# Two-sided SBUF pool layout and a reworked opening of the first FFN: x loads, transposes, square sums and normalisation moved earlier

A Trainium2 kernel in Tile, reviewed for correctness before it was run.

## The reference

~~~python
import math
import jax, jax.numpy as jnp
from jax import lax
import numpy as np
D_MODEL = 2048
BATCH = 1
SEQ = 256
DEPTH = 1
D_MIX = D_MODEL
D_LRU = D_MIX // 2
D_SC = D_MIX - D_LRU
N_LRU_HEADS = 8
LRU_HEAD_DIM = D_LRU // N_LRU_HEADS
N_SC_HEADS = 8
LRU_CONV_WIDTH = 4
SC_CONV_WIDTH = 3
LRU_C = 8.0
D_FF = 5632
FFN_RESIDUAL_SCALE = 0.5
NORM_EPS = 1e-6
D_IN_PROJ = 2 * D_LRU + 3 * D_SC
kernel_name = "hawk_shortconv_macaron_hybrid"
def rms_norm(x, gain):
    xf = x.astype(jnp.float32)
    var = jnp.mean(xf * xf, axis=-1, keepdims=True)
    return (xf * lax.rsqrt(var + NORM_EPS) * gain.astype(jnp.float32)).astype(x.dtype)
def swiglu_ffn(x, w_gate, w_up, w_down):
    return (jax.nn.silu(x @ w_gate) * (x @ w_up)) @ w_down
def causal_depthwise_conv(x, w):
    K = w.shape[0]
    S = x.shape[1]
    xp = jnp.pad(x, ((0, 0), (K - 1, 0), (0, 0)))
    y = xp[:, 0:S] * w[0]
    for k in range(1, K):
        y = y + xp[:, k:k + S] * w[k]
    return y
def _lru_combine(left, right):
    a_l, b_l = left
    a_r, b_r = right
    return a_l * a_r, a_r * b_l + b_r
def rg_lru(x, w_a, b_a, w_i, b_i, lam):
    Bsz, S, W = x.shape
    xh = x.reshape(Bsz, S, N_LRU_HEADS, LRU_HEAD_DIM)
    r = jax.nn.sigmoid(jnp.einsum('bshi,hij->bshj', xh, w_a) + b_a).reshape(Bsz, S, W)
    i = jax.nn.sigmoid(jnp.einsum('bshi,hij->bshj', xh, w_i) + b_i).reshape(Bsz, S, W)
    log_a = -LRU_C * r.astype(jnp.float32) * jax.nn.softplus(-lam.astype(jnp.float32))
    a = jnp.exp(log_a)
    mult = jnp.sqrt(-jnp.expm1(2.0 * log_a))
    u = mult * (i * x).astype(jnp.float32)
    _, h = lax.associative_scan(_lru_combine, (a, u), axis=1)
    return h.astype(x.dtype)
def setup_inputs(seed: int = 0) -> dict:
    key = jax.random.key(seed)
    ks = jax.random.split(key, 32)
    f32 = jnp.float32
    def normal(k, shape, fan_in):
        return jax.random.normal(k, shape, f32) * (fan_in ** -0.5)
    def gain(k, shape):
        return 1.0 + 0.02 * jax.random.normal(k, shape, f32)
    def small(k, shape):
        return 0.01 * jax.random.normal(k, shape, f32)
    L = DEPTH
    a0 = jax.random.uniform(ks[13], (L, D_LRU), f32, 0.9, 0.999) ** (1.0 / LRU_C)
    lru_lambda = jnp.log(a0) - jnp.log1p(-a0)
    return {
        "x": jax.random.normal(ks[0], (BATCH, SEQ, D_MODEL), f32),
        "ffn1_norm": gain(ks[1], (L, D_MODEL)),
        "ffn1_w_gate": normal(ks[2], (L, D_MODEL, D_FF), D_MODEL),
        "ffn1_w_up": normal(ks[3], (L, D_MODEL, D_FF), D_MODEL),
        "ffn1_w_down": normal(ks[4], (L, D_FF, D_MODEL), D_FF),
        "mix_norm": gain(ks[5], (L, D_MODEL)),
        "w_in": normal(ks[6], (L, D_MODEL, D_IN_PROJ), D_MODEL),
        "lru_conv_w": normal(ks[7], (L, LRU_CONV_WIDTH, D_LRU), LRU_CONV_WIDTH),
        "lru_conv_b": small(ks[8], (L, D_LRU)),
        "lru_w_a": normal(ks[9], (L, N_LRU_HEADS, LRU_HEAD_DIM, LRU_HEAD_DIM), LRU_HEAD_DIM),
        "lru_b_a": small(ks[10], (L, N_LRU_HEADS, LRU_HEAD_DIM)),
        "lru_w_i": normal(ks[11], (L, N_LRU_HEADS, LRU_HEAD_DIM, LRU_HEAD_DIM), LRU_HEAD_DIM),
        "lru_b_i": small(ks[12], (L, N_LRU_HEADS, LRU_HEAD_DIM)),
        "lru_lambda": lru_lambda,
        "sc_conv_w": normal(ks[14], (L, SC_CONV_WIDTH, D_SC), SC_CONV_WIDTH),
        "lru_out_norm": gain(ks[15], (L, D_LRU)),
        "sc_out_norm": gain(ks[16], (L, D_SC)),
        "w_out": normal(ks[17], (L, D_MIX, D_MODEL), D_MIX),
        "ffn2_norm": gain(ks[18], (L, D_MODEL)),
        "ffn2_w_gate": normal(ks[19], (L, D_MODEL, D_FF), D_MODEL),
        "ffn2_w_up": normal(ks[20], (L, D_MODEL, D_FF), D_MODEL),
        "ffn2_w_down": normal(ks[21], (L, D_FF, D_MODEL), D_FF),
        "final_norm": gain(ks[22], (D_MODEL,)),
    }
def reference(x, ffn1_norm, ffn1_w_gate, ffn1_w_up, ffn1_w_down, mix_norm, w_in,
              lru_conv_w, lru_conv_b, lru_w_a, lru_b_a, lru_w_i, lru_b_i, lru_lambda,
              sc_conv_w, lru_out_norm, sc_out_norm, w_out,
              ffn2_norm, ffn2_w_gate, ffn2_w_up, ffn2_w_down, final_norm):
    for l in range(DEPTH):
        x = x + FFN_RESIDUAL_SCALE * swiglu_ffn(rms_norm(x, ffn1_norm[l]),
                                                ffn1_w_gate[l], ffn1_w_up[l], ffn1_w_down[l])
        z = rms_norm(x, mix_norm[l]) @ w_in[l]
        o = 0
        lru_x = z[..., o:o + D_LRU]; o += D_LRU
        lru_gate = z[..., o:o + D_LRU]; o += D_LRU
        sc_b = z[..., o:o + D_SC]; o += D_SC
        sc_c = z[..., o:o + D_SC]; o += D_SC
        sc_x = z[..., o:o + D_SC]
        xc = causal_depthwise_conv(lru_x, lru_conv_w[l]) + lru_conv_b[l]
        h = rg_lru(xc, lru_w_a[l], lru_b_a[l], lru_w_i[l], lru_b_i[l], lru_lambda[l])
        y_lru = h * jax.nn.gelu(lru_gate, approximate=True)
        y_sc = sc_b * causal_depthwise_conv(sc_c * sc_x, sc_conv_w[l])
        y = jnp.concatenate([rms_norm(y_lru, lru_out_norm[l]),
                             rms_norm(y_sc, sc_out_norm[l])], axis=-1)
        x = x + y @ w_out[l]
        x = x + FFN_RESIDUAL_SCALE * swiglu_ffn(rms_norm(x, ffn2_norm[l]),
                                                ffn2_w_gate[l], ffn2_w_up[l], ffn2_w_down[l])
    return rms_norm(x, final_norm)
_drawn_inputs = setup_inputs
def setup_inputs(seed=0):
    import zlib
    import numpy as np
    out = dict(_drawn_inputs(seed))
    spreads = {}
    factors = {'ffn1_norm': 4.861,
     'lru_b_a': 49.762,
     'lru_b_i': 30.866,
     'lru_out_norm': 109.378,
     'sc_out_norm': 110.947,
     'ffn2_norm': 27.404,
     'final_norm': 22.639}
    for name, (base, spread) in spreads.items():
        noise = np.random.default_rng([zlib.crc32(name.encode()), seed]).standard_normal(out[name].shape)
        drawn = base * np.exp(spread * noise) if base else spread * noise
        out[name] = __import__('jax').numpy.asarray(drawn.astype(out[name].dtype))
    for name, factor in factors.items():
        out[name] = (out[name] * factor).astype(out[name].dtype)
    return out
~~~

## The kernel before

This version passed the check below.

~~~python
import math
from collections import deque
from contextlib import ExitStack
import concourse.bass as bass
import concourse.tile as tile
from concourse import mybir
from concourse._compat import with_exitstack
from concourse.masks import make_identity
F32 = mybir.dt.float32
F32R = mybir.dt.float32r
AF = mybir.ActivationFunctionType
ALU = mybir.AluOpType
AX = mybir.AxisListType
P = 128
D = 2048
S = 256
FF = 5632
NT = S // P
KD = D // P
KF = FF // P
CW = 512
NC_D = D // CW
UK = 4
NH = 8
EPS = 1e-6
SQRT_FLOOR = 2.0**-114
class Engine:
    pinned = False
    def __init__(self, tc, engine):
        self.tc, self.engine = tc, engine
    def __getattr__(self, name):
        def call(*args, **kwargs):
            ins = getattr(self.engine, name)(*args, **kwargs)
            return self.tc.keep_in_program_order(ins) if Engine.pinned else ins
        return call
@with_exitstack
def hybrid_block(ctx: ExitStack, tc: tile.TileContext, a: dict, out: bass.AP):
    nc = tc.nc
    Engine.pinned = False
    dve, act, pe = (Engine(tc, e) for e in (nc.vector, nc.scalar, nc.tensor))
    x = a["x"][0]
    out = out[0]
    pending = deque()
    owed = [0.0]
    def defer(cost, fn):
        pending.append((cost, fn))
    def flush():
        while pending:
            pending.popleft()[1]()
    def pump(budget):
        owed[0] = min(owed[0], 0.0) + budget
        while pending and owed[0] > 0:
            cost, fn = pending.popleft()
            fn()
            owed[0] -= cost
    const = ctx.enter_context(tc.tile_pool(name="const", bufs=1))
    raws = ctx.enter_context(tc.tile_pool(name="raws", bufs=3))
    splits = ctx.enter_context(tc.tile_pool(name="splits", bufs=2))
    bigs = ctx.enter_context(tc.tile_pool(name="bigs", bufs=10))
    work = ctx.enter_context(tc.tile_pool(name="work", bufs=2))
    psum = ctx.enter_context(tc.tile_pool(name="psum", bufs=8, space=bass.MemoryType.PSUM))
    def bank(name):
        return psum.tile([P, 512], F32, tag="ps", name=name)
    def f32(ap):
        return ap.bitcast(F32)
    xres = const.tile([P, NT, D], F32, name="xres")
    def load_x(c):
        cs = slice(c * CW, (c + 1) * CW)
        nc.sync.dma_start(xres[:, :, cs], x[:, cs].rearrange("(t p) d -> p t d", p=P))
    ident = const.tile([P, P], F32, name="ident")
    make_identity(nc, ident)
    ones = const.tile([P, P], F32, name="ones")
    dve.memset(ones, 1.0)
    vec = {}
    def load_vectors(group, name, engine):
        n = sum(g[2] for g in group)
        rows = const.tile([n, P], F32, name=f"rows_{name}")
        cols = const.tile([P, n], F32, name=f"cols_{name}")
        at = 0
        for key, ap, k in group:
            engine.dma_start(rows[at : at + k, :], ap.rearrange("(r p) -> r p", p=P))
            vec[key] = cols[:, at : at + k]
            at += k
        def turn():
            pv = bank(f"pv_{name}")
            pe.transpose(pv[:, :n], rows, ident[:n, :n])
            dve.tensor_copy(cols, pv[:, :n])
        return turn
    first_turn = load_vectors([("ffn1_norm", a["ffn1_norm"][0], 16)], "first", nc.sync)
    load_x(0)
    first_turn()
    turns = [
        load_vectors(
            [
                ("mix_norm", a["mix_norm"][0], 16),
                ("ffn2_norm", a["ffn2_norm"][0], 16),
                ("lru_lambda", a["lru_lambda"][0], 8),
                ("lru_conv_b", a["lru_conv_b"][0], 8),
                ("lru_b_a", a["lru_b_a"][0].rearrange("h d -> (h d)"), 8),
                ("lru_b_i", a["lru_b_i"][0].rearrange("h d -> (h d)"), 8),
                ("lru_out_norm", a["lru_out_norm"][0], 8),
                ("sc_out_norm", a["sc_out_norm"][0], 8),
            ],
            "many",
            nc.gpsimd,
        ),
        load_vectors(
            [
                ("lru_conv_w", a["lru_conv_w"][0].rearrange("k d -> (k d)"), 32),
                ("sc_conv_w", a["sc_conv_w"][0].rearrange("k d -> (k d)"), 24),
            ],
            "conv",
            nc.gpsimd,
        ),
    ]
    def big(name):
        return bigs.tile([P, UK, 2 * S], F32R, tag="big", name=name)
    extra = []
    turn_of = {"raw": 0, "split": 0, "hold": False}
    def load(src, name, pieces=((0, UK),), loaded=None, kept=False):
        if kept is None and extra and not turn_of["hold"]:
            turn_of["raw"] += 1
            kept = turn_of["raw"] % 5 > 2
        if kept:
            raw = extra[0].tile([P, UK, CW], F32, tag="kept", name=f"raw_{name}", bufs=2)
        else:
            raw = raws.tile([P, UK, CW], F32, tag="raw", name=f"raw_{name}")
        for i, e in pieces:
            nc.sync.dma_start(raw[:, i:e, :], src[i * P : e * P].rearrange("(j p) c -> p j c", p=P))
            if loaded:
                loaded(i)
        return raw
    def parts_of(raw, name, pieces=((0, 2), (2, UK)), split=None):
        pool, bufs = splits, 2
        if extra:
            turn_of["split"] += 1
            if turn_of["split"] % 3 == 0:
                pool, bufs = extra[0], 1
        hi = pool.tile([P, UK, CW], F32R, tag="hi", name=f"hi_{name}", bufs=bufs)
        lo = pool.tile([P, UK, CW], F32R, tag="lo", name=f"lo_{name}", bufs=bufs)
        for i, e in pieces:
            if split:
                split(i)
            act.copy(hi[:, i:e, :], raw[:, i:e, :])
            if split:
                dve.tensor_tensor(lo[:, i:e, :], raw[:, i:e, :], f32(hi[:, i:e, :]), op=ALU.subtract)
        if not split:
            dve.tensor_tensor(lo, raw, f32(hi), op=ALU.subtract)
        return [(hi[:, j, :], lo[:, j, :]) for j in range(UK)]
    def unit(src, name):
        return parts_of(load(src, name, kept=None), name)
    def stationary(tile, t):
        return [(tile[:, j, t * P : (t + 1) * P], tile[:, j, S + t * P : S + (t + 1) * P]) for j in range(UK)]
    def multiply(targets, blk, apart=False):
        more = dict(skip_group_check=True) if apart else {}
        for ps, st, begin, _ in targets:
            for j in range(UK):
                pe.matmul(ps, st[j][0], blk[j][0], start=begin and j == 0, stop=False, **more)
                pe.matmul(ps, st[j][1], blk[j][0], start=False, stop=False, **more)
        for ps, st, _, end in targets:
            for j in range(UK):
                pe.matmul(ps, st[j][0], blk[j][1], start=False, stop=end and j == UK - 1, **more)
    class Norm:
        def __init__(self, name, gain):
            self.name, self.gain = name, gain
            self.xT = [None] * (KD // UK)
            self.ss = work.tile([P, NT, NC_D], F32, tag="ss", name=f"ss_{name}")
        def squares(self, c):
            for t in range(NT):
                junk = work.tile([P, CW], F32, tag="junk", name=f"junk_{self.name}_{c}_{t}", bufs=1)
                act.activation(
                    junk, xres[:, t, c * CW : (c + 1) * CW], AF.Square, accum_out=self.ss[:, t, c : c + 1]
                )
        def turn(self, ks, plain=None):
            for k in ks:
                pt = bank(f"pt_{self.name}_{k}")[:, :S]
                for t in range(NT):
                    pe.transpose(pt[:, t * P : (t + 1) * P], xres[:, t, k * P : (k + 1) * P], ident)
                g = self.gain[:, k : k + 1]
                if k % UK == 0:
                    self.xT[k // UK] = big(f"xT_{self.name}_{k // UK}")
                xT = self.xT[k // UK][:, k % UK, :]
                hi, lo = xT[:, :S], xT[:, S:]
                act.activation(hi, pt, AF.Copy, scale=g)
                if plain:
                    for t in range(NT):
                        act.activation(plain[t][:, k % UK, :], pt[:, t * P : (t + 1) * P], AF.Copy, scale=g)
                dve.scalar_tensor_tensor(lo, pt, g, f32(hi), op0=ALU.mult, op1=ALU.subtract)
        def later(self, c):
            defer(1.6, lambda: self.turn(range(4 * c, 4 * c + 4)))
            defer(0.1, lambda: self.squares(c))
        def factor(self):
            tot = work.tile([P, NT], F32, tag="tot", name=f"tot_{self.name}")
            dve.reduce_sum(tot, self.ss, axis=AX.X)
            self.r = inv_sqrt(tot, D, self.name)
        def rows(self):
            pb = bank(f"pb_{self.name}")
            for t in range(NT):
                dg = work.tile([P, P], F32, tag="diag", name=f"diag_{self.name}_{t}")
                dve.tensor_scalar(dg, ident, self.r[:, t : t + 1], None, op0=ALU.mult)
                pe.matmul(pb[:, t * P : (t + 1) * P], ones, dg, start=True, stop=True)
            self.bc = work.tile([P, S], F32, tag="bc", name=f"bc_{self.name}")
            dve.tensor_copy(self.bc, pb[:, :S])
    def inv_sqrt(tot, n, name, w=NT):
        def t(tag):
            return work.tile([P, w], F32, tag=f"{tag}{w}", name=f"{tag}_{name}")
        v, s, y, q, r = (t(tag) for tag in "vsyqr")
        dve.tensor_scalar(v, tot, 1.0 / n, EPS, op0=ALU.mult, op1=ALU.add)
        act.activation(s, v, AF.Sqrt)
        dve.reciprocal(y, s)
        dve.tensor_tensor(q, y, y, op=ALU.mult)
        dve.tensor_tensor(q, q, v, op=ALU.mult)
        dve.tensor_scalar(q, q, -0.5, 1.5, op0=ALU.mult, op1=ALU.add)
        dve.tensor_tensor(r, y, q, op=ALU.mult)
        return r
    def columns(w, c0, xT, name):
        ps = [bank(f"ps_{name}_{f}") for f in range(4)]
        for u in range(KD // UK):
            blk = unit(w[u * UK * P : (u + 1) * UK * P, c0 : c0 + CW], f"{name}_{u}")
            for part in range(2):
                for j in range(UK):
                    x = xT[u][:, j, :]
                    for f in range(4):
                        wf = blk[j][part][:, f * P : (f + 1) * P]
                        if part == 0:
                            pe.matmul(ps[f], wf, x, start=u == 0 and j == 0, stop=False)
                        else:
                            end = u == KD // UK - 1 and j == UK - 1
                            pe.matmul(ps[f][:, :S], wf, x[:, :S], start=False, stop=end)
            pump(1.5)
        return ps
    def product(w, c, us, y, name, stagger=False, between=None):
        ps = [bank(f"ps_{name}_{t}") for t in range(NT)]
        cs = slice(c * CW, (c + 1) * CW)
        late = []
        for i, u in enumerate(us):
            blk = unit(w[u * UK * P : (u + 1) * UK * P, cs], f"{name}_{u}")
            begin, end = i == 0, i == len(us) - 1
            if stagger and i >= len(us) - 2:
                late.append((u, blk, begin, end))
            else:
                multiply([(ps[t], stationary(y(u), t), begin, end) for t in range(NT)], blk)
            if between:
                between(i)
            pump(1.5)
        for t in range(NT):
            for u, blk, begin, end in late:
                multiply([(ps[t], stationary(y(u), t), begin, end)], blk)
        return ps
    def seven_of(sf, x0, x1, v, spare, parts):
        a11, a12, a21, a22 = v[0, 0], v[0, 1], v[1, 0], v[1, 1]
        parts = iter(parts)
        def split(i, q):
            hi, lo = next(parts)
            act.copy(hi, q)
            dve.tensor_tensor(lo, q, f32(hi), op=ALU.subtract)
            sf[i] = [(hi[:, j, :], lo[:, j, :]) for j in range(UK)]
        sf.update({0: stationary(x0, 0), 1: stationary(x1, 0), 3: stationary(x1, 1)})
        dve.tensor_tensor(spare, a21, a22, op=ALU.add)
        split(4, spare)
        def rest():
            dve.tensor_tensor(a21, a11, a21, op=ALU.subtract)
            dve.tensor_tensor(a11, spare, a11, op=ALU.subtract)
            split(5, a11)
            split(6, a21)
            dve.tensor_tensor(a12, a12, a11, op=ALU.subtract)
            split(2, a12)
        return rest
    def quad(tile):
        return tile.rearrange("p (j c) -> p j c", j=UK)
    def seven(w, rows, cols, sf, xs, name, keep, done, between=None):
        a, c, e, d = (bank(f"ps_{name}_{n}") for n in "aced")
        def get(u, n, kept=False):
            src = w[u * UK * P : (u + 1) * UK * P, cols[n] : cols[n] + CW]
            return load(src, f"{name}_{u}{n}", kept=kept)
        (r0, r1), two = rows, len(xs) > 1
        w11, w12 = get(r0, 0, True), get(r0, 1, True)
        b2, w22 = get(xs[0][0], 1), get(r1, 1)
        b3 = get(xs[1][0], 1) if two else None
        a2, w21 = get(xs[0][0], 0), get(r1, 0)
        a3 = get(xs[1][0], 0) if two else None
        def snap(ps, n):
            s = keep(f"{n}_{name}")
            act.copy(s, ps)
            return s
        def product_of(i, raw, ps, begin=False, end=True):
            multiply([(ps, sf[i], begin, end)], parts_of(raw, f"{name}_p{i}"), True)
        def usual(i, raw, n, *targets):
            blk = parts_of(raw, f"{name}_x{i}{n}")
            multiply([(ps, stationary(xs[i][1], t), b, z) for ps, t, b, z in targets], blk, True)
        product_of(0, w11, a, True)
        s1 = snap(a, "s1")
        dve.tensor_tensor(w11, w12, w11, op=ALU.subtract)
        product_of(4, w11, c, True)
        s5 = snap(c, "s5")
        if between:
            between(0)
        usual(0, b2, 1, (e, 1, True, not two), (c, 0, False, False))
        if between:
            between(1)
        dve.tensor_tensor(w11, w22, w11, op=ALU.subtract)
        product_of(5, w11, a)
        u2 = snap(a, "u2")
        if between:
            between(2)
        if two:
            usual(1, b3, 1, (e, 1, False, True), (c, 0, False, False))
        dve.tensor_tensor(w12, w22, w12, op=ALU.subtract)
        product_of(6, w12, a)
        u3 = snap(a, "u3")
        done(1, 1, e, [u3, s5])
        product_of(2, w22, c)
        done(0, 1, c, [u2])
        usual(0, a2, 0, (d, 0, True, False), (a, 1, False, False))
        dve.tensor_tensor(w11, w21, w11, op=ALU.subtract)
        product_of(3, w11, a, end=not two)
        if two:
            usual(1, a3, 0, (a, 1, False, True), (d, 0, False, False))
        done(1, 0, a, [])
        product_of(1, w21, d)
        done(0, 0, d, [s1])
    def ffn(tag, norm, after, opening=False):
        with tc.tile_pool(name=f"ffn{tag}", bufs=1) as fp:
            extra.append(fp)
            turn_of["hold"] = True
            wg, wu, wd = (a[f"ffn{tag}_w_{s}"][0] for s in ("gate", "up", "down"))
            def keep(name, dt=F32):
                return fp.tile([P, CW], dt, tag="keep", name=name, bufs=13)
            hidden = {}
            turned = {}
            waiting = []
            def turn_hidden(u, t, h, again):
                if u not in hidden:
                    hidden[u] = big(f"h{tag}_{u}")
                pt = bank(f"ph{tag}_{u}_{t}")
                for j in range(UK):
                    pe.transpose(pt[:, j * P : (j + 1) * P], h[:, j * P : (j + 1) * P], ident)
                pt = pt.rearrange("p (j c) -> p j c", j=UK)
                hi = hidden[u][:, :, t * P : (t + 1) * P]
                lo = hidden[u][:, :, S + t * P : S + (t + 1) * P]
                act.copy(hi, pt)
                dve.tensor_tensor(lo, pt, f32(hi), op=ALU.subtract)
                if again:
                    act.copy(quad(h), pt)
                    turned[u, t] = quad(h)
            def settle():
                while waiting:
                    turn_hidden(*waiting.pop(0))
            units, vs, sf = [], {}, {}
            def room(u):
                for t in range(NT):
                    vs[t, u] = quad(keep(f"v{tag}_{u}_{t}"))
                return {t: vs[t, u] for t in range(NT)}
            def plain(u):
                x = f32(norm.xT[u])
                for t, v in room(u).items():
                    dve.tensor_tensor(
                        v, x[:, :, t * P : (t + 1) * P], x[:, :, S + t * P : S + (t + 1) * P], op=ALU.add
                    )
            def normalise(u):
                if u == len(units):
                    units.append(big(f"x{tag}_{u}"))
                for t in range(NT):
                    hi, lo = (slice(o + t * P, o + (t + 1) * P) for o in (0, S))
                    v = vs[t, u]
                    dve.tensor_tensor(v, v, norm.bc[:, hi].unsqueeze(1).to_broadcast([P, UK, P]), op=ALU.mult)
                    act.copy(units[u][:, :, hi], v)
                    dve.tensor_tensor(units[u][:, :, lo], v, f32(units[u][:, :, hi]), op=ALU.subtract)
            def sums():
                if not left:
                    pair = [big(f"xs{tag}_{i}") for i in range(2)]
                    halves = [(b[:, :, o : o + P], b[:, :, o + P : o + S]) for b in pair for o in (0, S)]
                    left.append(seven_of(sf, units[0], units[1], vs, quad(keep(f"spare{tag}")), halves))
                else:
                    left.pop()()
            left = []
            if opening:
                follow = {
                    (0, "u"): [lambda: plain(0)],
                    (1, "u"): [flush, lambda: plain(1)],
                    (2, "g"): [norm.rows, lambda: normalise(0)],
                    (2, "u"): [lambda: normalise(1), sums],
                    (3, "g"): [lambda: normalise(2)],
                }
            else:
                follow = {
                    (0, "g"): [flush],
                    (0, "u"): [norm.factor, lambda: plain(0)],
                    (1, "g"): [norm.rows, lambda: plain(1), lambda: normalise(0)],
                    (1, "u"): [lambda: normalise(1), sums, lambda: plain(2)],
                    (2, "g"): [lambda: normalise(2), lambda: plain(3)],
                }
            ps = {(m, t): bank(f"ps_{m}{tag}_0_{t}") for m in "gu" for t in range(NT)}
            Engine.pinned = opening
            for u in range(KD // UK):
                for m, w in (("g", wg), ("u", wu)):
                    n = f"{m}{tag}_0_{u}"
                    src = w[u * UK * P : (u + 1) * UK * P, :CW]
                    if opening and (u, m) == (0, "g"):
                        pieces = ((0, 1), (1, 2), (2, 4))
                        raw = load(src, n, pieces, lambda i: load_x(1) if i == 1 else None)
                        blk = parts_of(raw, n, pieces, lambda i: norm.turn((i,) if i < 2 else (2, 3)))
                        for j in range(UK):
                            for t in range(NT):
                                yh, yl = stationary(norm.xT[u], t)[j]
                                pe.matmul(ps[m, t], yh, blk[j][0], start=j == 0, stop=False)
                                pe.matmul(ps[m, t], yl, blk[j][0], start=False, stop=False)
                                pe.matmul(ps[m, t], yh, blk[j][1], start=False, stop=False)
                        continue
                    raw = load(src, n)
                    if opening and u < 2 and m == "u":
                        load_x(u + 2)
                    blk = parts_of(raw, n, ((0, 2), (2, 4)), (lambda i: None) if opening else None)
                    if opening and u < 3 and m == ("u" if u < 2 else "g"):
                        if u == 2:
                            norm.squares(3)
                            norm.factor()
                        norm.turn(range(4 * u + 4, 4 * u + 8), room(u + 1) if u else None)
                        for c in ((0, 1), (2,), ())[u]:
                            norm.squares(c)
                    multiply([(ps[m, t], stationary(norm.xT[u], t), u == 0, u == 3) for t in range(NT)], blk)
                    pump(1.5)
                    if (u, m) == (1, "u"):
                        Engine.pinned = False
                    for fn in follow.get((u, m), ()):
                        fn()
            units.append(big(f"x{tag}_3"))
            xs = list(enumerate(units))[2:]
            for t in range(NT):
                sg = keep(f"sg{tag}_0_{t}")
                act.activation(sg, ps["g", t], AF.Silu, scale=norm.r[:, t : t + 1])
                dve.scalar_tensor_tensor(sg, ps["u", t], norm.r[:, t : t + 1], sg, op0=ALU.mult, op1=ALU.mult)
                waiting.append((0, t, sg, False))
            turn_of["hold"] = False
            def down(last):
                us = sorted(set(hidden) | {w[0] for w in waiting})
                m, n = us[-2:]
                def update(c, t, *parts):
                    xr = xres[:, t, c * CW : (c + 1) * CW]
                    for p in parts:
                        dve.scalar_tensor_tensor(xr, p, 0.5, xr, op0=ALU.mult, op1=ALU.add)
                    if last:
                        after(c, t)
                for c in (0, 3):
                    end = last and tag == 2 and c == NC_D - 1
                    ps = product(
                        wd, c, us[:-2] + [n, m], hidden.get, f"d{tag}_{m}_{c}", end,
                        (lambda i: settle()) if c == 0 else None,
                    )
                    Engine.pinned = end
                    for t in range(NT):
                        update(c, t, ps[t])
                    if c == 0:
                        sh = {}
                        seven_of(
                            sh, hidden[m], hidden[n],
                            {(t, i): turned[u, t] for t in range(NT) for i, u in ((0, m), (1, n))},
                            quad(keep(f"hspare{tag}_{m}")),
                            [[quad(keep(f"hs{tag}_{m}_{i}_{z}", F32R)) for z in range(2)] for i in range(4)],
                        )()
                        got = {}
                        def add(t, b, ps, tiles):
                            got[t, b] = [ps] + tiles
                            if (0, b) in got and (1, b) in got:
                                for i in range(NT):
                                    update(2 - b, i, *got[i, b])
                        if tag == 1 and m == 5:
                            prepare()
                        seven(wd, (m, n), (2 * CW, CW), sh, [(u, hidden[u]) for u in us[:-2]], f"d{tag}_{m}", keep, add)
                hidden.clear()
                turned.clear()
            for s in range(5):
                cs = (CW + 2 * s * CW, 2 * CW + 2 * s * CW)
                sg = {}
                def total(ps, tiles):
                    for p in tiles[1:]:
                        dve.tensor_tensor(tiles[0], tiles[0], p, op=ALU.add)
                    if not tiles:
                        return ps
                    dve.tensor_tensor(tiles[0], ps, tiles[0], op=ALU.add)
                    return tiles[0]
                def gate(t, n, ps, tiles):
                    g = total(ps, tiles)
                    sg[t, n] = tiles[0] if tiles else keep(f"z{tag}_{s}")
                    act.activation(sg[t, n], g, AF.Silu)
                def up(t, n, ps, tiles):
                    dve.tensor_tensor(sg[t, n], total(ps, tiles), sg[t, n], op=ALU.mult)
                    if (t, n) == (1, 0):
                        settle()
                    waiting.append((1 + 2 * s + n, t, sg[t, n], s % 2 == 0))
                def meanwhile(i):
                    if i == 1:
                        settle()
                    elif s == 0:
                        (sums, lambda: normalise(3))[i // 2]()
                seven(wg, (0, 1), cs, sf, xs, f"g{tag}_{s}", keep, gate, meanwhile)
                seven(wu, (0, 1), cs, sf, xs, f"u{tag}_{s}", keep, up)
                if s % 2 == 0:
                    down(s == 4)
            extra.clear()
    def small(name):
        return const.tile([P, NH], F32, name=name)
    sp2, hba, hbi = small("sp2"), small("hba"), small("hbi")
    def prepare():
        for t in turns:
            t()
        lam = vec["lru_lambda"]
        m, e, den, sr, s2, pl = (small(f"lam_{n}") for n in ("abs", "exp", "den", "s", "s2", "poly"))
        act.activation(m, lam, AF.Abs)
        act.activation(e, m, AF.Exp, scale=-1.0)
        dve.tensor_scalar(den, e, 2.0, None, op0=ALU.add)
        dve.reciprocal(den, den)
        dve.tensor_tensor(sr, e, den, op=ALU.mult)
        dve.tensor_tensor(s2, sr, sr, op=ALU.mult)
        dve.tensor_scalar(pl, s2, 2.0 / 17, None, op0=ALU.mult)
        for d in (15, 13, 11, 9, 7, 5, 3):
            dve.scalar_tensor_tensor(pl, pl, 2.0 / d, s2, op0=ALU.add, op1=ALU.mult)
        dve.scalar_tensor_tensor(pl, pl, 2.0, sr, op0=ALU.add, op1=ALU.mult)
        dve.tensor_scalar(sp2, lam, -2.0, 0.0, op0=ALU.mult, op1=ALU.max)
        dve.scalar_tensor_tensor(sp2, pl, 2.0, sp2, op0=ALU.mult, op1=ALU.add)
        dve.tensor_scalar(hba, vec["lru_b_a"], 0.5, None, op0=ALU.mult)
        dve.tensor_scalar(hbi, vec["lru_b_i"], 0.5, None, op0=ALU.mult)
    n1 = Norm("n1", vec["ffn1_norm"])
    held = {}
    def to_mixer(c, t):
        if t == 0:
            if c == 0:
                held["nm"] = Norm("nm", vec["mix_norm"])
        else:
            held["nm"].later(c)
    ffn(1, n1, to_mixer, True)
    nm = held["nm"]
    with tc.tile_pool(name="mixer", bufs=1) as mp, tc.tile_pool(name="mixw", bufs=2) as mw:
        wgate = {}
        def gate_weights(key, src):
            raw = raws.tile([P, NH, P], F32, tag="raw", name=f"rawgate_{key}")
            nc.sync.dma_start(raw, src.rearrange("h i j -> i h j"))
            both = bigs.tile([P, 2, NH, P], F32R, tag="big", name=f"gate_{key}")
            hi, lo = both[:, 0], both[:, 1]
            act.copy(hi, raw)
            dve.tensor_tensor(lo, raw, f32(hi), op=ALU.subtract)
            wgate[key] = (hi, lo)
        yT = []
        acc = mp.tile([P, 2, S], F32, name="acc")
        bc2 = mp.tile([P, S], F32, name="bc2")
        w_in = a["w_in"][0]
        cw, scw = vec["lru_conv_w"], vec["sc_conv_w"]
        zx, gv, hs, vs, ds, ts, cc, ys, xcs = ({} for _ in range(9))
        def tmp(tag, name, w=S, dt=F32, bufs=2):
            return mw.tile([P, w], dt, tag=tag, name=f"{tag}_{name}", bufs=bufs)
        def halves(ps, name):
            b = tmp("half", name, bufs=4)
            act.copy(b, ps[:, S:])
            return b
        def conv_lru(q):
            z = zx.pop(q)
            xc = tmp("xc", q, bufs=3)
            act.activation(
                xc, z[:, :S], AF.Identity, scale=cw[:, q : q + 1], bias=vec["lru_conv_b"][:, q : q + 1]
            )
            for kk in range(1, 4):
                w1 = cw[:, 8 * kk + q : 8 * kk + q + 1]
                dve.scalar_tensor_tensor(xc, z[:, kk : kk + S], w1, xc, op0=ALU.mult, op1=ALU.add)
            xcs[q] = xc
        def gates(q):
            xc = xcs.pop(q)
            xs = tmp("xs", q, 2 * S, F32R)
            act.copy(xs[:, :S], xc)
            dve.tensor_tensor(xs[:, S:], xc, f32(xs[:, :S]), op=ALU.subtract)
            th = {}
            for g, hb in (("a", hba), ("i", hbi)):
                hi, lo = wgate[g]
                pg = bank(f"pgate_{g}_{q}")
                pe.matmul(pg[:, :S], hi[:, q, :], xs[:, :S], start=True, stop=False)
                pe.matmul(pg[:, :S], hi[:, q, :], xs[:, S:], start=False, stop=False)
                pe.matmul(pg[:, :S], lo[:, q, :], xs[:, :S], start=False, stop=True)
                th[g] = tmp(f"th{g}", q, bufs=1)
                act.activation(th[g], pg[:, :S], AF.Tanh, bias=hb[:, q : q + 1], scale=0.5)
            T = hs[q]
            sp = sp2[:, q : q + 1]
            act.activation(T, th["a"], AF.Tanh, bias=sp, scale=sp)
            v = vs[q // 4][:, (q % 4) * S : (q % 4 + 1) * S]
            dve.scalar_tensor_tensor(v, th["i"], 1.0, xc, op0=ALU.add, op1=ALU.mult)
        def roots(half):
            T = ts[half]
            d = tmp("d", half, 4 * S, bufs=1)
            dve.tensor_scalar(d, T, 1.0, None, op0=ALU.add)
            dve.tensor_scalar(T, T, SQRT_FLOOR, None, op0=ALU.max)
            act.activation(T, T, AF.Sqrt)
            ds[half] = d
        def inverse(q):
            d = ds[q // 4][:, (q % 4) * S : (q % 4 + 1) * S]
            dve.reciprocal(d, d)
        def drive(half):
            T, v, d = ts[half], vs[half], ds[half]
            dve.tensor_tensor(v, v, d, op=ALU.mult)
            dve.tensor_tensor(v, v, T, op=ALU.mult)
            dve.tensor_scalar(d, d, 2.0, -1.0, op0=ALU.mult, op1=ALU.add)
        def scan(q):
            o = slice((q % 4) * S, (q % 4 + 1) * S)
            d, v = ds[q // 4][:, o], vs[q // 4][:, o]
            dve.tensor_tensor_scan(hs[q], d, v, 0.0, op0=ALU.mult, op1=ALU.add)
        def finish(y, k, gain, grp, first):
            sq = tmp("ysq", k)
            act.activation(sq, y, AF.Square)
            ac = acc[:, grp, :]
            if first:
                dve.tensor_copy(ac, sq)
            else:
                dve.tensor_tensor(ac, ac, sq, op=ALU.add)
            hi, lo = yT[k // UK][:, k % UK, :S], yT[k // UK][:, k % UK, S:]
            act.activation(hi, y, AF.Copy, scale=gain)
            dve.scalar_tensor_tensor(lo, y, gain, f32(hi), op0=ALU.mult, op1=ALU.subtract)
        def gelu(q):
            g = gv.pop(q)
            g2 = tmp("g2", q)
            act.activation(g2, g, AF.Square)
            act.activation(g2, g2, AF.Copy, scale=0.044715, bias=1.0)
            dve.tensor_tensor(g2, g2, g, op=ALU.mult)
            act.activation(g2, g2, AF.Tanh, scale=math.sqrt(2.0 / math.pi))
            dve.scalar_tensor_tensor(g2, g2, 1.0, g, op0=ALU.add, op1=ALU.mult)
            dve.scalar_tensor_tensor(g2, g2, 0.5, hs.pop(q), op0=ALU.mult, op1=ALU.mult)
            finish(g2, q, vec["lru_out_norm"][:, q : q + 1], 0, q == 0)
        def conv_short(q):
            z = cc.pop(q)
            dve.tensor_tensor(z[:, 2:], z[:, 2:], bc2, op=ALU.mult)
            y = tmp("y", q, bufs=8)
            act.activation(y, z[:, :S], AF.Copy, scale=scw[:, q : q + 1])
            for kk in range(1, 3):
                w1 = scw[:, 8 * kk + q : 8 * kk + q + 1]
                dve.scalar_tensor_tensor(y, z[:, kk : kk + S], w1, y, op0=ALU.mult, op1=ALU.add)
            dve.tensor_tensor(y, y, bc, op=ALU.mult)
            ys[q] = y
        def lru_x(ps, half):
            qs = range(4 * half, 4 * half + 4)
            for f, q in enumerate(qs):
                z = tmp("zx", q, S + 3, bufs=4)
                nc.gpsimd.memset(z[:, :3], 0.0)
                b = halves(ps[f], f"x{q}")
                dve.tensor_tensor(b, ps[f][:, :S], b, op=ALU.add)
                dve.tensor_tensor(z[:, 3:], b, bc, op=ALU.mult)
                zx[q] = z
            ts[half] = tmp("T", half, 4 * S)
            vs[half] = tmp("v", half, 4 * S, bufs=1)
            for q in qs:
                hs[q] = ts[half][:, (q % 4) * S : (q % 4 + 1) * S]
                defer(1.2, lambda q=q: conv_lru(q))
                defer(0.8, lambda q=q: gates(q))
            defer(1.2, lambda: roots(half))
            for q in qs:
                defer(1.7, lambda q=q: inverse(q))
            defer(2.8, lambda: drive(half))
            for q in qs:
                defer(0.6, lambda q=q: scan(q))
        def lru_gate(ps, half):
            for f in range(4):
                q = 4 * half + f
                g = tmp("g", q, bufs=4)
                b = halves(ps[f], f"g{q}")
                dve.tensor_tensor(g, ps[f][:, :S], b, op=ALU.add)
                dve.tensor_tensor(g, g, bc, op=ALU.mult)
                gv[q] = g
                defer(1.9, lambda q=q: gelu(q))
        def sc_c(ps, half):
            for f in range(4):
                q = 4 * half + f
                c = tmp("cc", q, S + 2, bufs=5)
                nc.gpsimd.memset(c[:, :2], 0.0)
                act.copy(c[:, 2:], ps[f][:, S:])
                dve.tensor_tensor(c[:, 2:], ps[f][:, :S], c[:, 2:], op=ALU.add)
                cc[q] = c
        def sc_x(ps, half):
            for f in range(4):
                q = 4 * half + f
                c = cc[q][:, 2:]
                b = halves(ps[f], f"sx{q}")
                dve.tensor_tensor(b, ps[f][:, :S], b, op=ALU.add)
                dve.tensor_tensor(c, b, c, op=ALU.mult)
                defer(1.5, lambda q=q: conv_short(q))
        def sc_b(ps, half):
            if any(4 * half + f not in ys for f in range(4)):
                flush()
            for f in range(4):
                q = 4 * half + f
                y = ys.pop(q)
                b = halves(ps[f], f"b{q}")
                dve.tensor_tensor(b, ps[f][:, :S], b, op=ALU.add)
                dve.tensor_tensor(y, b, y, op=ALU.mult)
                defer(0.8, lambda q=q, y=y: finish(y, NH + q, vec["sc_out_norm"][:, q : q + 1], 1, q == 0))
        order = [
            (lru_x, 0, 0), (lru_x, 0, 1), (sc_c, 3, 0), (lru_gate, 1, 0), (sc_x, 4, 0),
            (lru_gate, 1, 1), (sc_c, 3, 1), (sc_x, 4, 1), (sc_b, 2, 0), (sc_b, 2, 1),
        ]
        for i, (use, part, half) in enumerate(order):
            ps = columns(w_in, part * (D // 2) + half * CW, nm.xT, f"in_{part}_{half}")
            if i == 0:
                flush()
                nm.factor()
                nm.rows()
                bc = nm.bc
                dve.tensor_tensor(bc2, bc, bc, op=ALU.mult)
                gate_weights("a", a["lru_w_a"][0])
                gate_weights("i", a["lru_w_i"][0])
                yT += [big(f"yT_{u}") for u in range(KD // UK)]
            use(ps, half)
        n2 = Norm("n2", vec["ffn2_norm"])
        w_out = a["w_out"][0]
        rs = []
        for c in range(NC_D):
            cs = slice(c * CW, (c + 1) * CW)
            for g in range(2):
                if c == 0 and g == 1:
                    flush()
                ps = product(w_out, c, (2 * g, 2 * g + 1), yT.__getitem__, f"o{c}_{g}")
                if c == 0:
                    pst = bank(f"pst_{g}")
                    for t in range(NT):
                        pe.matmul(
                            pst[:, t : t + 1], acc[:, g, t * P : (t + 1) * P], ones[:, :1], start=True, stop=True
                        )
                    tot = work.tile([P, NT], F32, tag="tot", name=f"tot_y{g}")
                    dve.tensor_copy(tot, pst[:, :NT])
                    rs.append(inv_sqrt(tot, D // 2, f"y{g}"))
                for t in range(NT):
                    xr = xres[:, t, cs]
                    dve.scalar_tensor_tensor(xr, ps[t], rs[g][:, t : t + 1], xr, op0=ALU.mult, op1=ALU.add)
            n2.later(c)
    fss = const.tile([P, NT, NC_D], F32, name="fss")
    ov = out.rearrange("(t p) d -> p t d", p=P)
    def last(c, t):
        if c == 0 and t == 0:
            held["fin"] = bigs.tile([P, D], F32, tag="big", name="fin")
            nc.scalar.dma_start(held["fin"], a["final_norm"].partition_broadcast(P))
        fin = held["fin"]
        cs = slice(c * CW, (c + 1) * CW)
        xr = xres[:, t, cs]
        part = fss[:, t, c : c + 1]
        junk = work.tile([P, CW], F32, tag="junk", name=f"junk_f_{c}_{t}", bufs=1)
        act.activation(junk, xr, AF.Square, accum_out=part)
        def single(tag):
            return work.tile([P, 1], F32, tag=tag, name=f"{tag}_{t}")
        if c < NC_D - 1:
            dve.scalar_tensor_tensor(xr, xr, -0.5, fin[:, cs], op0=ALU.mult, op1=ALU.mult)
            if c == NC_D - 2:
                pre = held[t] = single("pre")
                dve.reduce_sum(pre, fss[:, t, : c + 1], axis=AX.X)
                dve.tensor_scalar(pre, pre, 1.0 / D, EPS, op0=ALU.mult, op1=ALU.add)
                if t == 0:
                    lastgain = fin[:, D - CW :]
                    dve.tensor_scalar(lastgain, lastgain, -0.5, None, op0=ALU.mult)
                act.activation(single("root"), pre, AF.Sqrt)
            return
        v, y, q, r = (single(f"f{n}") for n in "vyqr")
        act.activation(y, part, AF.Sqrt, bias=held[t], scale=1.0 / D)
        dve.reciprocal(y, y)
        dve.scalar_tensor_tensor(v, part, 1.0 / D, held[t], op0=ALU.mult, op1=ALU.add)
        dve.scalar_tensor_tensor(q, v, y, y, op0=ALU.mult, op1=ALU.mult)
        dve.scalar_tensor_tensor(r, q, -3.0, y, op0=ALU.add, op1=ALU.mult)
        for engine, begin, end in ((act, 0, 256), (dve, 1536, 2048), (act, 256, 768), (dve, 768, 1536)):
            o = slice(begin, end)
            xo = xres[:, t, o]
            if begin == D - CW:
                dve.scalar_tensor_tensor(xo, xo, r, fin[:, o], op0=ALU.mult, op1=ALU.mult)
            elif engine is act:
                act.activation(xo, xo, AF.Copy, scale=r)
            else:
                dve.tensor_scalar(xo, xo, r, None, op0=ALU.mult)
            nc.sync.dma_start(ov[:, t, o], xo)
    ffn(2, n2, last)
_INS = [
    "x", "ffn1_norm", "ffn1_w_gate", "ffn1_w_up", "ffn1_w_down", "mix_norm", "w_in",
    "lru_conv_w", "lru_conv_b", "lru_w_a", "lru_b_a", "lru_w_i", "lru_b_i", "lru_lambda",
    "sc_conv_w", "lru_out_norm", "sc_out_norm", "w_out",
    "ffn2_norm", "ffn2_w_gate", "ffn2_w_up", "ffn2_w_down", "final_norm",
]
def kernel(**inputs):
    import numpy as _np
    import concourse.bacc as _bacc
    import concourse.tile as _tile
    from concourse import mybir as _mybir
    from concourse.bass_utils import run_bass_kernel_spmd as _run
    nc = _bacc.Bacc("TRN2", target_bir_lowering=False, num_devices=1, dynamic_dma_scratch_size=2048)
    arrays, args = {}, {}
    for name in _INS:
        v = _np.ascontiguousarray(inputs[name])
        arrays[f"in_{name}_dram"] = v
        args[name] = nc.dram_tensor(
            f"in_{name}_dram", v.shape, _mybir.dt.from_np(v.dtype), kind="ExternalInput"
        ).ap()
    o = nc.dram_tensor("out_0_dram", (1, S, D), F32, kind="ExternalOutput").ap()
    with _tile.TileContext(nc) as tc:
        hybrid_block(tc, args, o)
    r = _run(nc, [arrays], core_ids=[0])
    return r.results[0]["out_0_dram"]
~~~

## The change

The change places the pools on two sides of SBUF and gives the residual stream `xres` its own pool. It shortens the start of the kernel by first loading only the 128 columns of x that the first transpose needs, with the rest interleaved with the weight loads. Transposes now sit between the high and low matmuls of a block through a `middle` hook. The norm factor, the normalised units and the seven-product sums are brought forward so that they are ready before the first `seven` call.

~~~diff
--- before.py
+++ after.py
@@ -52,26 +52,29 @@
         while pending and owed[0] > 0:
             cost, fn = pending.popleft()
             fn()
             owed[0] -= cost
-    const = ctx.enter_context(tc.tile_pool(name="const", bufs=1))
-    raws = ctx.enter_context(tc.tile_pool(name="raws", bufs=3))
-    splits = ctx.enter_context(tc.tile_pool(name="splits", bufs=2))
-    bigs = ctx.enter_context(tc.tile_pool(name="bigs", bufs=10))
-    work = ctx.enter_context(tc.tile_pool(name="work", bufs=2))
+    const = ctx.enter_context(tc.tile_pool(name="const", bufs=1, side="left"))
+    splits = ctx.enter_context(tc.tile_pool(name="splits", bufs=2, side="left"))
+    bigs = ctx.enter_context(tc.tile_pool(name="bigs", bufs=10, side="left"))
+    stream = ctx.enter_context(tc.tile_pool(name="stream", bufs=1, side="right"))
+    raws = ctx.enter_context(tc.tile_pool(name="raws", bufs=3, side="right"))
+    work = ctx.enter_context(tc.tile_pool(name="work", bufs=2, side="right"))
     psum = ctx.enter_context(tc.tile_pool(name="psum", bufs=8, space=bass.MemoryType.PSUM))
     def bank(name):
         return psum.tile([P, 512], F32, tag="ps", name=name)
     def f32(ap):
         return ap.bitcast(F32)
-    xres = const.tile([P, NT, D], F32, name="xres")
-    def load_x(c):
-        cs = slice(c * CW, (c + 1) * CW)
+    xres = stream.tile([P, NT, D], F32, name="xres")
+    def load_x(c, begin=0, end=CW):
+        cs = slice(c * CW + begin, c * CW + end)
         nc.sync.dma_start(xres[:, :, cs], x[:, cs].rearrange("(t p) d -> p t d", p=P))
     ident = const.tile([P, P], F32, name="ident")
     make_identity(nc, ident)
     ones = const.tile([P, P], F32, name="ones")
     dve.memset(ones, 1.0)
+    early = const.tile([P, 1], F32, name="early")
+    act.activation(early, ones[:, :1], AF.Copy, scale=1.0)
     vec = {}
     def load_vectors(group, name, engine):
         n = sum(g[2] for g in group)
         rows = const.tile([n, P], F32, name=f"rows_{name}")
@@ -85,10 +88,10 @@
             pv = bank(f"pv_{name}")
             pe.transpose(pv[:, :n], rows, ident[:n, :n])
             dve.tensor_copy(cols, pv[:, :n])
         return turn
+    load_x(0, 0, P)
     first_turn = load_vectors([("ffn1_norm", a["ffn1_norm"][0], 16)], "first", nc.sync)
-    load_x(0)
     first_turn()
     turns = [
         load_vectors(
             [
@@ -150,14 +153,16 @@
     def unit(src, name):
         return parts_of(load(src, name, kept=None), name)
     def stationary(tile, t):
         return [(tile[:, j, t * P : (t + 1) * P], tile[:, j, S + t * P : S + (t + 1) * P]) for j in range(UK)]
-    def multiply(targets, blk, apart=False):
+    def multiply(targets, blk, apart=False, middle=None):
         more = dict(skip_group_check=True) if apart else {}
         for ps, st, begin, _ in targets:
             for j in range(UK):
                 pe.matmul(ps, st[j][0], blk[j][0], start=begin and j == 0, stop=False, **more)
                 pe.matmul(ps, st[j][1], blk[j][0], start=False, stop=False, **more)
+        if middle:
+            middle()
         for ps, st, _, end in targets:
             for j in range(UK):
                 pe.matmul(ps, st[j][0], blk[j][1], start=False, stop=end and j == UK - 1, **more)
     class Norm:
@@ -319,9 +324,9 @@
         done(1, 0, a, [])
         product_of(1, w21, d)
         done(0, 0, d, [s1])
     def ffn(tag, norm, after, opening=False):
-        with tc.tile_pool(name=f"ffn{tag}", bufs=1) as fp:
+        with tc.tile_pool(name=f"ffn{tag}", bufs=1, side="left") as fp:
             extra.append(fp)
             turn_of["hold"] = True
             wg, wu, wd = (a[f"ffn{tag}_w_{s}"][0] for s in ("gate", "up", "down"))
             def keep(name, dt=F32):
@@ -376,12 +381,14 @@
             left = []
             if opening:
                 follow = {
                     (0, "u"): [lambda: plain(0)],
-                    (1, "u"): [flush, lambda: plain(1)],
-                    (2, "g"): [norm.rows, lambda: normalise(0)],
-                    (2, "u"): [lambda: normalise(1), sums],
-                    (3, "g"): [lambda: normalise(2)],
+                    (1, "g"): [lambda: plain(1)],
+                    (1, "u"): [flush, norm.rows, lambda: normalise(0), lambda: plain(2)],
+                    (2, "g"): [lambda: normalise(1), sums],
+                    (2, "u"): [lambda: normalise(2)],
+                    (3, "g"): [sums],
+                    (3, "u"): [lambda: normalise(3)],
                 }
             else:
                 follow = {
                     (0, "g"): [flush],
@@ -397,9 +404,9 @@
                     n = f"{m}{tag}_0_{u}"
                     src = w[u * UK * P : (u + 1) * UK * P, :CW]
                     if opening and (u, m) == (0, "g"):
                         pieces = ((0, 1), (1, 2), (2, 4))
-                        raw = load(src, n, pieces, lambda i: load_x(1) if i == 1 else None)
+                        raw = load(src, n, pieces, lambda i: load_x(0, P) if i == 0 else None)
                         blk = parts_of(raw, n, pieces, lambda i: norm.turn((i,) if i < 2 else (2, 3)))
                         for j in range(UK):
                             for t in range(NT):
                                 yh, yl = stationary(norm.xT[u], t)[j]
@@ -407,25 +414,31 @@
                                 pe.matmul(ps[m, t], yl, blk[j][0], start=False, stop=False)
                                 pe.matmul(ps[m, t], yh, blk[j][1], start=False, stop=False)
                         continue
                     raw = load(src, n)
-                    if opening and u < 2 and m == "u":
-                        load_x(u + 2)
+                    if opening and u + (m == "u") < 4 and u < 2:
+                        load_x(u + (m == "u") + (u > 0))
                     blk = parts_of(raw, n, ((0, 2), (2, 4)), (lambda i: None) if opening else None)
-                    if opening and u < 3 and m == ("u" if u < 2 else "g"):
-                        if u == 2:
-                            norm.squares(3)
+                    middle = None
+                    if opening:
+                        middle = {
+                            (0, "u"): lambda: norm.turn(range(4, 8)),
+                            (1, "u"): lambda: norm.turn(range(8, 12)),
+                            (2, "g"): lambda: norm.turn(range(12, 16), room(3)),
+                        }.get((u, m))
+                        for c in {(0, "u"): (0,), (1, "g"): (1, 2, 3)}.get((u, m), ()):
+                            norm.squares(c)
+                        if (u, m) == (1, "g"):
                             norm.factor()
-                        norm.turn(range(4 * u + 4, 4 * u + 8), room(u + 1) if u else None)
-                        for c in ((0, 1), (2,), ())[u]:
-                            norm.squares(c)
-                    multiply([(ps[m, t], stationary(norm.xT[u], t), u == 0, u == 3) for t in range(NT)], blk)
+                    targets = [(ps[m, t], stationary(norm.xT[u], t), u == 0, u == 3) for t in range(NT)]
+                    multiply(targets, blk, middle=middle)
                     pump(1.5)
                     if (u, m) == (1, "u"):
                         Engine.pinned = False
                     for fn in follow.get((u, m), ()):
                         fn()
-            units.append(big(f"x{tag}_3"))
+            if len(units) < 4:
+                units.append(big(f"x{tag}_3"))
             xs = list(enumerate(units))[2:]
             for t in range(NT):
                 sg = keep(f"sg{tag}_0_{t}")
                 act.activation(sg, ps["g", t], AF.Silu, scale=norm.r[:, t : t + 1])
@@ -490,9 +503,9 @@
                     waiting.append((1 + 2 * s + n, t, sg[t, n], s % 2 == 0))
                 def meanwhile(i):
                     if i == 1:
                         settle()
-                    elif s == 0:
+                    elif s == 0 and not opening:
                         (sums, lambda: normalise(3))[i // 2]()
                 seven(wg, (0, 1), cs, sf, xs, f"g{tag}_{s}", keep, gate, meanwhile)
                 seven(wu, (0, 1), cs, sf, xs, f"u{tag}_{s}", keep, up)
                 if s % 2 == 0:
@@ -529,9 +542,9 @@
         else:
             held["nm"].later(c)
     ffn(1, n1, to_mixer, True)
     nm = held["nm"]
-    with tc.tile_pool(name="mixer", bufs=1) as mp, tc.tile_pool(name="mixw", bufs=2) as mw:
+    with tc.tile_pool(name="mixer", bufs=1, side="left") as mp, tc.tile_pool(name="mixw", bufs=2, side="left") as mw:
         wgate = {}
         def gate_weights(key, src):
             raw = raws.tile([P, NH, P], F32, tag="raw", name=f"rawgate_{key}")
             nc.sync.dma_start(raw, src.rearrange("h i j -> i h j"))
~~~

## The check

The check is the build for the chip, then a run in the instruction-level simulator with its race detector on. The run must end, and the outputs must be finite and agree with the reference within bounds. The ways it can end:

A. it passes
B. a data race: two accesses to the same memory (SBUF, PSUM or DRAM) that nothing orders, a PSUM bank conflict among them
C. a semaphore race: a wait that different increments can meet, or an increment or clear that is not ordered with a wait and can change what the wait sees
D. deadlock or hang: instructions wait on each other for ever, whether the build finds the cycle, the simulator stops, or the run times out
E. NaN or inf turns up in an output or on the way
F. wrong values: finite, but they differ from the reference by more than the check allows
G. a read of memory that was never written or still holds another tile's data, or an access out of bounds
H. the build refuses the kernel: no space, an operand or instruction that the hardware rules do not allow, or a check of the builder such as low-precision accumulation
I. the chip stops the program with an error

## The review, before the run

**Order of x loads against readers (highest risk).** `xres` is filled only by `load_x`, so each reader in the opening needs its chunk issued earlier in the code.

- Before the loop: `load_x(0, 0, P)` writes columns 0–127.
- (0,"g"): `load_x(0, P) if i == 0` writes 128–511. The branch ends in `continue`, so nothing else loads here.
- (0,"u"): `load_x(u + (m == "u") + (u > 0))` is `load_x(0+1+0)`, chunk 1.
- (1,"g"): `load_x(1+0+1)`, chunk 2.
- (1,"u"): `load_x(1+1+1)`, chunk 3, columns 1536–2047.

The transposes agree with this. `turn(range(4, 8))` runs at (0,"u"), `range(8, 12)` at (1,"u") and `range(12, 16)` at (2,"g"), each with its chunk already issued.

The square sums do not agree. `{(0, "u"): (0,), (1, "g"): (1, 2, 3)}` makes (1,"g") call `squares(1)`, `squares(2)` and `squares(3)`. Chunk 3 is first issued one trip later, at (1,"u").

So `act.activation(junk, xres[:, t, c * CW : (c + 1) * CW], AF.Square, ...)` with c = 3 reads `xres[:, t, 1536:2048]` for t = 0 and 1 with no writer before it. The scheduler cannot repair this. Dependencies follow code order, so the later DMA becomes a write after read and must wait for the bad read. `Engine.pinned` is also still true there.

The previous version called `squares(3)` at (2,"g"), after `load_x(3)` at (1,"u"), which was sound.

`xres` is the first tile of its pool and is never recycled, so those bytes were never written and hold the simulator's NaN fill. If the run continued, `ss[:, t, 3]` would be NaN. `factor()` would pass it to `norm.r`, `rows()` to `norm.bc`, and every later value would be lost.

**SBUF space.** Per partition:
- bigs 80 KiB, splits 32, raws 24, `xres` 16.
- ffn pool 16 + 16 + 26 = 58 KiB.
- const about 3.5 KiB, work about 6 KiB.

The sum is near 219.5 KiB of 224, beside a DMA scratch setting of 2048 bytes. Only `early` is new. The mixer pools come to about 57 KiB, below the ffn pool they replace. Splitting sides keeps the sum and the nesting order.

**`big` slots (10).** xT 0–3, x1_0–x1_3 and two `xs` tiles make exactly ten before any release is needed. `if len(units) < 4` avoids a second x1_3, because `normalise(3)` at (3,"u") already appends it. No slot cycle.

**`keep` slots (13).** Eight v tiles, one spare and two `sg` give eleven before `seven`. The v tiles of units 2 and 3 now come free earlier than before.

**PSUM.** The four gate/up banks stay open. The pt and pb banks rotate through the other four, the pt banks emptied by ScalarE and VectorE, the pb bank by VectorE. `middle` puts transposes between matmuls of an open group but in other banks, so no start flag clears a live sum.

**Pinned order.** PE runs high matmuls, transposes, then low matmuls. The evacuations wait on earlier PE work, VectorE's also on the `hi` that ScalarE writes before it. No cycle found.

**Normalisation sequence.** `factor` at (1,"g") precedes `norm.rows` and `normalise(0)` at (1,"u"). `plain(2)` follows `turn(range(8, 12))`. `room(3)` is called inside its lambda, before `normalise(3)`. The first `sums` builds sf[4] and the second pops `rest`. `meanwhile` skips both when `opening`. These are consistent.

**Races and semaphores.** Tile generates all waits, and no manual synchronisation was added. `early` is written from `ones` after its memset and never read.

**Least trust:** the `(1, "g"): (1, 2, 3)` entry against the `load_x` expression above it. The first bad event is a read of never-written SBUF. The remaining doubt is whether the tool reports it as that or as the NaN it produces.

A 2%, B 1%, C 0.5%, D 2%, E 34%, F 1%, G 57%, H 2%, I 0.5%

Forecast: G

## The result

The version read memory that it had not written, or went out of bounds.

~~~text
RuntimeError: Attempt to read data for sbuf tensor xres_76 (id: 6) accessed memory that's uninitialized
~~~

## The repair

A later version passed the same check. Against the failing version:

~~~diff
--- before.py
+++ after.py
@@ -415,8 +415,9 @@
                                 pe.matmul(ps[m, t], yh, blk[j][1], start=False, stop=False)
                         continue
                     raw = load(src, n)
-                    if opening and u + (m == "u") < 4 and u < 2:
-                        load_x(u + (m == "u") + (u > 0))
+                    if opening:
+                        for c in {(0, "u"): (1,), (1, "g"): (2, 3)}.get((u, m), ()):
+                            load_x(c)
                     blk = parts_of(raw, n, ((0, 2), (2, 4)), (lambda i: None) if opening else None)
                     middle = None
                     if opening:
~~~

## Why

**The fault.** Two tables in the opening of the first FFN disagree about chunk 3 of x, which is columns 1536 to 2047 of `xres`. One decides when a chunk is loaded, the other when its squares are summed.

The load side is `load_x(u + (m == "u") + (u > 0))`, under a condition that holds for u = 0 and 1. The (0,"g") trip leaves by `continue` before reaching it, so the calls work out as follows:

- Before the loop: `load_x(0, 0, P)` writes columns 0 to 127.
- (0,"g"): `load_x(0, P)` writes columns 128 to 511.
- (0,"u"): 0 + 1 + 0 gives chunk 1.
- (1,"g"): 1 + 0 + 1 gives chunk 2.
- (1,"u"): 1 + 1 + 1 gives chunk 3.

The use side is `{(0, "u"): (0,), (1, "g"): (1, 2, 3)}`. In trip (1,"g") it calls `squares(1)`, `squares(2)` and `squares(3)`, and then `norm.factor()`. Chunks 1 and 2 have been issued by then. Chunk 3 is issued only in the next trip.

**How the message arises.** `squares(3)` issues `act.activation` with `AF.Square` on `xres[:, t, c * CW : (c + 1) * CW]` with c = 3. No earlier instruction writes those bytes.

Dependencies are taken from code order. The read therefore has no producer to wait for, and the DMA of chunk 3 follows it only as a write after a read. `xres` is the sole tile of the pool `stream` and has one slot, so the bytes had never been written. The simulator refused the read and named `xres_76`.

The other readers are covered. `norm.turn` reads chunk 0 in (0,"g"), chunk 1 in (0,"u"), chunk 2 in (1,"u") and chunk 3 in (2,"g"), each after its load in code order. `squares(0)` in (0,"u") follows both loads of chunk 0. That leaves `squares(3)` as the only read of `xres` in the opening without a writer.

The version before was sound here. It loaded chunk 3 in (1,"u") and called `norm.squares(3)` in (2,"g"). The change moved the sum two trips earlier, from (2,"g") to (1,"g"), but left that load in its trip.

**The repair.** It replaces the arithmetic by `{(0, "u"): (1,), (1, "g"): (2, 3)}`. The entry that cures the fault is the 3 in `(2, 3)`: `load_x(3)` is now issued in (1,"g"), before the `squares` loop of the same trip. The read then has a producer and waits for it. This is a true cure, because the sum now covers the real data.

Chunks 1 and 2 stay in the trips where they already were. Dropping the test `u + (m == "u") < 4` has no effect, since the sum is at most 2 for u < 2. The pool sides, the `middle` hook, the `early` activation and the new `follow` table are untouched by the repair, and the repaired version passed with them.

**Not settled.** The message gives the tensor but not the columns, the engine or t. That it was `squares(3)` follows from the trip count and from the repair, which moves that one load and nothing else that matters. What the bad sum would have done to the output was not run. The cost in time of loading chunks 2 and 3 together is not shown.

## On a chip

By the code it would do harm: the activation would sum the squares of whatever those SBUF bytes held, so the row factor `norm.r` and everything scaled by it would be wrong, most likely with no error raised. The copy of x in `xres` would be right until the first `update`, since chunk 3 is loaded afterwards, but each `update` would then add the wrong FFN output to it. This rests on the code alone; nothing shown says what SBUF holds at that moment on a chip.

## The review in hindsight

The review found the fault and chose the right letter. The deciding step was to evaluate `load_x(u + (m == "u") + (u > 0))` trip by trip and set it beside the `squares` table: "Chunk 3 is first issued one trip later, at (1,"u")." It also closed the way out through the scheduler, by noting that the later DMA becomes a write after a read. The repair moves exactly the load it named.

Its remaining doubt was how the fault would be reported, with 34% on NaN. The tool message settles that: the read itself was refused, before any NaN was reported. The passing run of the repaired version, which keeps the pool layout, the slot counts, the `middle` hook and the `follow` table, agrees with its lines clearing those areas.

## What to carry to other kernels

When a change moves a consumer earlier in an unrolled schedule, write out for each chunk the trip that issues its load and the trip of its first read, evaluating any index arithmetic with real numbers. Check each kind of reader separately: here the transposes matched the loads while the square sums did not. Automatic dependency tracking follows code order, so a load written after its reader is ordered behind the read and cannot feed it.
